# Modulation vectors computed as row dot products on the Vector engine from transposed weights, in place of per-partition accumulation and a PE reduction

A Trainium2 kernel in Tile, reviewed for correctness before it was run.

## The reference

~~~python
import math
import jax
import jax.numpy as jnp
from jax import lax
import numpy as np
D_MODEL = 1024
BATCH = 1
SEQ = 256
DEPTH = 2
GRID_W = 64
CTX_LEN = 256
EPS = 1e-6
NEG_INF = -1e30
N_MOD = 6
D_FF = 4 * D_MODEL
ROPE_BASE = 10000.0
HY_WIDTH = D_MODEL // 2
HY_SHORT = 3
HY_EMB = 33
HY_BANDS = (HY_EMB - 1) // 2
HY_HIDDEN = 64
HY_TARGET = 1e-2
HY_FAST_PCT = 0.3
HY_SLOW_PCT = 1.5
HY_MIN_DECAY = -math.log(HY_TARGET) / HY_SLOW_PCT
HY_MAX_DECAY = -math.log(HY_TARGET) / HY_FAST_PCT
ATT_HEADS = 8
ATT_KV_HEADS = 2
ATT_GROUP = ATT_HEADS // ATT_KV_HEADS
HEAD_DIM = 64
ATT_WIDTH = ATT_HEADS * HEAD_DIM
KV_WIDTH = ATT_KV_HEADS * HEAD_DIM
WINDOW = 128
BLOCK = 128
EV_IN = 3 * HY_WIDTH + ATT_WIDTH + 2 * KV_WIDTH
EV_OUT = HY_WIDTH + ATT_WIDTH
RET_HEADS = 4
RET_DK = D_MODEL // RET_HEADS
RET_DV = 2 * RET_DK
RET_CHUNK = 128
RET_QK = RET_HEADS * RET_DK
RET_V = RET_HEADS * RET_DV
OD_IN = 2 * RET_QK + 3 * RET_V
OD_OUT = RET_V
N_EVEN = (DEPTH + 1) // 2
N_ODD = DEPTH // 2
kernel_name = 'hybrid_hyena_swa_retention_dit'
def rms_norm(x, g):
    xf = x.astype(jnp.float32)
    y = xf * lax.rsqrt(jnp.mean(xf * xf, axis=-1, keepdims=True) + EPS)
    return (y * g.astype(jnp.float32)).astype(x.dtype)
def modulate(h, shift, scale):
    return h * (1 + scale) + shift
def sq_relu_mlp(h, w1, w2):
    return jnp.square(jax.nn.relu(h @ w1)) @ w2
def rotate_half(x, cos, sin):
    x1, x2 = jnp.split(x, 2, axis=-1)
    return jnp.concatenate([x1 * cos - x2 * sin, x2 * cos + x1 * sin], axis=-1)
def rope_2d(x, pos_row, pos_col):
    half, quarter = HEAD_DIM // 2, HEAD_DIM // 4
    inv = ROPE_BASE ** (-jnp.arange(quarter, dtype=jnp.float32) / quarter)
    parts = []
    for xa, pos in ((x[..., :half], pos_row), (x[..., half:], pos_col)):
        ang = pos[:, None] * inv[None, :]
        parts.append(rotate_half(xa, jnp.cos(ang)[:, None, :].astype(x.dtype), jnp.sin(ang)[:, None, :].astype(x.dtype)))
    return jnp.concatenate(parts, axis=-1)
def rope_1d(x, pos):
    inv = ROPE_BASE ** (-jnp.linspace(0.0, 1.0, RET_DK // 2, dtype=jnp.float32))
    ang = pos[:, None] * inv[None, :]
    return rotate_half(x, jnp.cos(ang), jnp.sin(ang))
def short_conv(u, w, b):
    L = u.shape[1]
    up = jnp.pad(u, ((0, 0), (1, 1), (0, 0)))
    return up[:, :L] * w[0] + up[:, 1:L + 1] * w[1] + up[:, 2:] * w[2] + b
def hyena_filter_freq(L, w1, b1, w2, b2, w3, freq, decay):
    f32 = jnp.float32
    t = (jnp.arange(L, dtype=f32) / L)[:, None]
    bands = jnp.linspace(1e-4, HY_BANDS - 1, HY_BANDS, dtype=f32)
    ang = 2.0 * math.pi * t * bands[None, :]
    z = jnp.concatenate([t, jnp.cos(ang), -jnp.sin(ang)], axis=-1)
    fr = freq.astype(f32)
    hid = jnp.sin(fr * (z @ w1.astype(f32) + b1.astype(f32)))
    hid = jnp.sin(fr * (hid @ w2.astype(f32) + b2.astype(f32)))
    h = (hid @ w3.astype(f32)).reshape(L, 2, HY_WIDTH)
    h = h * jnp.exp(-t[:, :, None] * jnp.abs(decay.astype(f32))[None])
    h_pos, h_neg = h[:, 0], h[1:, 1]
    norm = jnp.sqrt(jnp.sum(h_pos * h_pos, axis=0) + jnp.sum(h_neg * h_neg, axis=0))
    h_circ = jnp.concatenate([h_pos, jnp.zeros((1, HY_WIDTH), f32), h_neg[::-1]], axis=0) / norm
    return jnp.fft.rfft(h_circ, axis=0)
def hyena(u, conv_w, conv_b, bias, filt):
    L = u.shape[1]
    x0, x1, v = jnp.split(short_conv(u, conv_w, conv_b), 3, axis=-1)
    z = v * x1
    hf = hyena_filter_freq(L, *filt)
    zf = jnp.fft.rfft(z.astype(jnp.float32), n=2 * L, axis=1)
    y = jnp.fft.irfft(zf * hf[None], n=2 * L, axis=1)[:, :L].astype(z.dtype)
    return x0 * (y + z * bias)
def softmax_with_sink(s, sink):
    col = jnp.broadcast_to(sink, s.shape[:-1] + (1,))
    return jax.nn.softmax(jnp.concatenate([s, col], axis=-1), axis=-1)[..., :-1]
def latent_window_attention(q, k, v, k_c, v_c, sink):
    B, S = q.shape[:2]
    nb = S // BLOCK
    n_win = 3 * BLOCK
    scale = HEAD_DIM ** -0.5
    qb = q.reshape(B, nb, BLOCK, ATT_KV_HEADS, ATT_GROUP, HEAD_DIM)
    def band(t):
        tp = jnp.pad(t, ((0, 0), (BLOCK, BLOCK), (0, 0), (0, 0))).reshape(B, nb + 2, BLOCK, ATT_KV_HEADS, HEAD_DIM)
        return jnp.concatenate([tp[:, :-2], tp[:, 1:-1], tp[:, 2:]], axis=2)
    kw, vw = band(k), band(v)
    q_off = jnp.arange(BLOCK)[:, None]
    k_off = jnp.arange(n_win)[None, :] - BLOCK
    key_pos = jnp.arange(nb)[:, None, None] * BLOCK + k_off[None]
    valid = (jnp.abs(q_off - k_off) <= WINDOW)[None] & (key_pos >= 0) & (key_pos < S)
    s_loc = jnp.einsum('bnqkgd,bnskd->bkgnqs', qb, kw).astype(jnp.float32) * scale
    s_loc = jnp.where(valid, s_loc, NEG_INF)
    s_ctx = jnp.einsum('bnqkgd,bckd->bkgnqc', qb, k_c).astype(jnp.float32) * scale
    sink_b = sink.astype(jnp.float32).reshape(1, ATT_KV_HEADS, ATT_GROUP, 1, 1, 1)
    p = softmax_with_sink(jnp.concatenate([s_loc, s_ctx], axis=-1), sink_b).astype(v.dtype)
    o = (jnp.einsum('bkgnqs,bnskd->bnqkgd', p[..., :n_win], vw)
         + jnp.einsum('bkgnqc,bckd->bnqkgd', p[..., n_win:], v_c))
    return o.reshape(B, S, ATT_WIDTH)
def context_attention(q_c, k_c, v_c, sink):
    B, Lc = q_c.shape[:2]
    qg = q_c.reshape(B, Lc, ATT_KV_HEADS, ATT_GROUP, HEAD_DIM)
    s = jnp.einsum('bqkgd,bskd->bkgqs', qg, k_c).astype(jnp.float32) * HEAD_DIM ** -0.5
    p = softmax_with_sink(s, sink.astype(jnp.float32).reshape(1, ATT_KV_HEADS, ATT_GROUP, 1, 1)).astype(v_c.dtype)
    return jnp.einsum('bkgqs,bskd->bqkgd', p, v_c).reshape(B, Lc, ATT_WIDTH)
def even_mixer(h_c, h_l, w_in, w_out, conv_w, conv_b, hy_w1, hy_b1, hy_w2, hy_b2, hy_w3, hy_freq,
               hy_decay, hy_bias, sink, pos_row, pos_col, need_ctx_out):
    filt = (hy_w1, hy_b1, hy_w2, hy_b2, hy_w3, hy_freq, hy_decay)
    i_q = 3 * HY_WIDTH
    i_k = i_q + ATT_WIDTH
    i_v = i_k + KV_WIDTH
    def heads(p):
        B, L, _ = p.shape
        return (p[..., i_q:i_k].reshape(B, L, ATT_HEADS, HEAD_DIM),
                p[..., i_k:i_v].reshape(B, L, ATT_KV_HEADS, HEAD_DIM),
                p[..., i_v:].reshape(B, L, ATT_KV_HEADS, HEAD_DIM))
    p_l = h_l @ w_in
    p_c = h_c @ w_in
    q_l, k_l, v_l = heads(p_l)
    q_c, k_c, v_c = heads(p_c)
    q_l = rope_2d(q_l, pos_row, pos_col)
    k_l = rope_2d(k_l, pos_row, pos_col)
    y_l = jnp.concatenate([hyena(p_l[..., :i_q], conv_w, conv_b, hy_bias, filt),
                           latent_window_attention(q_l, k_l, v_l, k_c, v_c, sink)], axis=-1) @ w_out
    y_c = None
    if need_ctx_out:
        y_c = jnp.concatenate([hyena(p_c[..., :i_q], conv_w, conv_b, hy_bias, filt),
                               context_attention(q_c, k_c, v_c, sink)], axis=-1) @ w_out
    return y_c, y_l
def chunk_retention(q, k, v, state, log_gamma):
    B, H, L, _ = q.shape
    n = L // RET_CHUNK
    idx = jnp.arange(RET_CHUNK, dtype=jnp.float32)
    diff = idx[:, None] - idx[None, :]
    dmask = jnp.exp(jnp.where(diff >= 0, diff[None] * log_gamma[:, None, None], -jnp.inf))
    xi = jnp.exp((idx + 1)[None, :] * log_gamma[:, None])[..., None]
    zeta = jnp.exp((RET_CHUNK - 1 - idx)[None, :] * log_gamma[:, None])[..., None]
    g_chunk = jnp.exp(RET_CHUNK * log_gamma)[:, None, None]
    def to_chunks(t):
        return t.reshape(B, H, n, RET_CHUNK, t.shape[-1]).transpose(2, 0, 1, 3, 4)
    def step(R, inp):
        qn, kn, vn = inp
        inner = jnp.einsum('bhid,bhjd->bhij', qn, kn) * dmask
        o = jnp.einsum('bhij,bhje->bhie', inner, vn) + jnp.einsum('bhid,bhde->bhie', qn * xi, R)
        R = g_chunk * R + jnp.einsum('bhjd,bhje->bhde', kn * zeta, vn)
        return R, o
    state, o = lax.scan(step, state, (to_chunks(q), to_chunks(k), to_chunks(v)))
    return o.transpose(1, 2, 0, 3, 4).reshape(B, H, L, RET_DV), state
def retention_direction(q_c, k_c, v_c, q_l, k_l, v_l, log_gamma):
    B, H, Lc = q_c.shape[:3]
    Ll = q_l.shape[2]
    pos_c = jnp.arange(Lc, dtype=jnp.float32)
    pos_l = Lc + jnp.arange(Ll, dtype=jnp.float32)
    state0 = jnp.zeros((B, H, RET_DK, RET_DV), jnp.float32)
    o_c, state_c = chunk_retention(rope_1d(q_c, pos_c), rope_1d(k_c, pos_c), v_c, state0, log_gamma)
    o_l, _ = chunk_retention(rope_1d(q_l, pos_l), rope_1d(k_l, pos_l), v_l, state_c, log_gamma)
    return o_c, o_l
def head_rms(o):
    o = o * lax.rsqrt(jnp.mean(o * o, axis=-1, keepdims=True) + EPS)
    B, H, L, dv = o.shape
    return o.transpose(0, 2, 1, 3).reshape(B, L, H * dv)
def retention_mixer(h_c, h_l, w_in, w_out, log_rate, need_ctx_out):
    def split(p):
        B, L, _ = p.shape
        f32 = jnp.float32
        q = p[..., :RET_QK].reshape(B, L, RET_HEADS, RET_DK).transpose(0, 2, 1, 3).astype(f32)
        k = p[..., RET_QK:2 * RET_QK].reshape(B, L, RET_HEADS, RET_DK).transpose(0, 2, 1, 3).astype(f32) * RET_DK ** -0.5
        v = p[..., 2 * RET_QK:2 * RET_QK + RET_V].reshape(B, L, RET_HEADS, RET_DV).transpose(0, 2, 1, 3).astype(f32)
        g_f = p[..., 2 * RET_QK + RET_V:2 * RET_QK + 2 * RET_V]
        g_b = p[..., 2 * RET_QK + 2 * RET_V:]
        return q, k, v, g_f, g_b
    q_l, k_l, v_l, gf_l, gb_l = split(h_l @ w_in)
    q_c, k_c, v_c, gf_c, gb_c = split(h_c @ w_in)
    log_gamma = -jnp.exp(log_rate.astype(jnp.float32))
    def flip(t):
        return t[:, :, ::-1]
    of_c, of_l = retention_direction(q_c, k_c, v_c, q_l, k_l, v_l, log_gamma[0])
    ob_c, ob_l = retention_direction(flip(q_c), flip(k_c), flip(v_c), flip(q_l), flip(k_l), flip(v_l), log_gamma[1])
    def merge(o_f, o_b, g_f, g_b):
        y = jax.nn.silu(g_f) * head_rms(o_f).astype(g_f.dtype) + jax.nn.silu(g_b) * head_rms(o_b).astype(g_b.dtype)
        return y @ w_out
    y_l = merge(of_l, flip(ob_l), gf_l, gb_l)
    y_c = None
    if need_ctx_out:
        y_c = merge(of_c, flip(ob_c), gf_c, gb_c)
    return y_c, y_l
def setup_inputs(seed: int = 0) -> dict:
    key = jax.random.key(seed)
    ks = jax.random.split(key, 32)
    D = D_MODEL
    def nrm(k, shape, scale):
        return jax.random.normal(k, shape, jnp.float32) * scale
    hy_base = jnp.linspace(HY_MIN_DECAY, HY_MAX_DECAY, HY_WIDTH, dtype=jnp.float32)
    ret_base = -(5.0 + jnp.arange(RET_HEADS, dtype=jnp.float32)) * math.log(2.0)
    return {
        'x': nrm(ks[0], (BATCH, SEQ, D), 1.0),
        'c': nrm(ks[1], (BATCH, D), 1.0),
        'ctx': nrm(ks[2], (BATCH, CTX_LEN, D), 1.0),
        'c_ctx': nrm(ks[3], (D,), 1.0),
        'ada_w': nrm(ks[4], (DEPTH, D, N_MOD * D), 0.5 * D ** -0.5),
        'ada_b': nrm(ks[5], (DEPTH, N_MOD * D), 0.01),
        'norm_mix_g': 1.0 + nrm(ks[6], (DEPTH, D), 0.02),
        'norm_mlp_g': 1.0 + nrm(ks[7], (DEPTH, D), 0.02),
        'mlp_w1': nrm(ks[8], (DEPTH, D, D_FF), D ** -0.5),
        'mlp_w2': nrm(ks[9], (DEPTH, D_FF, D), D_FF ** -0.5),
        'ev_w_in': nrm(ks[10], (N_EVEN, D, EV_IN), D ** -0.5),
        'ev_w_out': nrm(ks[11], (N_EVEN, EV_OUT, D), EV_OUT ** -0.5),
        'hy_conv_w': nrm(ks[12], (N_EVEN, HY_SHORT, 3 * HY_WIDTH), HY_SHORT ** -0.5),
        'hy_conv_b': nrm(ks[13], (N_EVEN, 3 * HY_WIDTH), 0.02),
        'hy_w1': nrm(ks[14], (N_EVEN, HY_EMB, HY_HIDDEN), HY_EMB ** -0.5),
        'hy_b1': nrm(ks[15], (N_EVEN, HY_HIDDEN), 0.1),
        'hy_w2': nrm(ks[16], (N_EVEN, HY_HIDDEN, HY_HIDDEN), HY_HIDDEN ** -0.5),
        'hy_b2': nrm(ks[17], (N_EVEN, HY_HIDDEN), 0.1),
        'hy_w3': nrm(ks[18], (N_EVEN, HY_HIDDEN, 2 * HY_WIDTH), HY_HIDDEN ** -0.5),
        'hy_freq': 1.0 + nrm(ks[19], (N_EVEN, HY_HIDDEN), 0.1),
        'hy_decay': hy_base * (1.0 + nrm(ks[20], (N_EVEN, 2, HY_WIDTH), 0.05)),
        'hy_bias': nrm(ks[21], (N_EVEN, HY_WIDTH), 1.0),
        'attn_sink': nrm(ks[22], (N_EVEN, ATT_HEADS), 0.5),
        'od_w_in': nrm(ks[23], (N_ODD, D, OD_IN), D ** -0.5),
        'od_w_out': nrm(ks[24], (N_ODD, OD_OUT, D), OD_OUT ** -0.5),
        'ret_log_rate': ret_base + nrm(ks[25], (N_ODD, 2, RET_HEADS), 0.05),
        'final_g': 1.0 + nrm(ks[26], (D,), 0.02),
    }
def reference(x, c, ctx, c_ctx, ada_w, ada_b, norm_mix_g, norm_mlp_g, mlp_w1, mlp_w2,
              ev_w_in, ev_w_out, hy_conv_w, hy_conv_b, hy_w1, hy_b1, hy_w2, hy_b2, hy_w3, hy_freq,
              hy_decay, hy_bias, attn_sink, od_w_in, od_w_out, ret_log_rate, final_g):
    n_tok = x.shape[1]
    rows = n_tok // GRID_W
    grid_r, grid_c = jnp.meshgrid(jnp.arange(rows, dtype=jnp.float32),
                                  jnp.arange(GRID_W, dtype=jnp.float32), indexing='ij')
    pos_row = grid_r.reshape(-1)
    pos_col = grid_c.reshape(-1)
    c_act = jax.nn.silu(c)
    cc_act = jax.nn.silu(c_ctx)
    for i in range(DEPTH):
        need_ctx_out = i < DEPTH - 1
        mod_l = (c_act @ ada_w[i] + ada_b[i])[:, None, :]
        mod_c = cc_act @ ada_w[i] + ada_b[i]
        sh_a, sc_a, g_a, sh_m, sc_m, g_m = jnp.split(mod_l, N_MOD, axis=-1)
        csh_a, csc_a, cg_a, csh_m, csc_m, cg_m = jnp.split(mod_c, N_MOD, axis=-1)
        h_l = modulate(rms_norm(x, norm_mix_g[i]), sh_a, sc_a)
        h_c = modulate(rms_norm(ctx, norm_mix_g[i]), csh_a, csc_a)
        j = i // 2
        if i % 2 == 0:
            y_c, y_l = even_mixer(h_c, h_l, ev_w_in[j], ev_w_out[j], hy_conv_w[j], hy_conv_b[j],
                                  hy_w1[j], hy_b1[j], hy_w2[j], hy_b2[j], hy_w3[j], hy_freq[j],
                                  hy_decay[j], hy_bias[j], attn_sink[j], pos_row, pos_col, need_ctx_out)
        else:
            y_c, y_l = retention_mixer(h_c, h_l, od_w_in[j], od_w_out[j], ret_log_rate[j], need_ctx_out)
        x = x + g_a * y_l
        x = x + g_m * sq_relu_mlp(modulate(rms_norm(x, norm_mlp_g[i]), sh_m, sc_m), mlp_w1[i], mlp_w2[i])
        if need_ctx_out:
            ctx = ctx + cg_a * y_c
            ctx = ctx + cg_m * sq_relu_mlp(modulate(rms_norm(ctx, norm_mlp_g[i]), csh_m, csc_m), mlp_w1[i], mlp_w2[i])
    return rms_norm(x, final_g)
_drawn_inputs = setup_inputs
def setup_inputs(seed=0):
    import zlib
    import numpy as np
    out = dict(_drawn_inputs(seed))
    spreads = {}
    factors = {'norm_mix_g': 3.505,
     'norm_mlp_g': 15.06,
     'hy_conv_b': 4.22,
     'attn_sink': 8.0,
     'final_g': 21.186,
     'od_w_in': 4.47,
     'od_w_out': 4.481,
     'ret_log_rate': 8.0}
    for name, (base, spread) in spreads.items():
        noise = np.random.default_rng([zlib.crc32(name.encode()), seed]).standard_normal(out[name].shape)
        drawn = base * np.exp(spread * noise) if base else spread * noise
        out[name] = jnp.asarray(drawn.astype(out[name].dtype))
    for name, factor in factors.items():
        out[name] = (out[name] * factor).astype(out[name].dtype)
    return out
~~~

## The kernel before

This version passed the check below.

Parts that the change does not touch are left out, as marked.

~~~python
import math
from contextlib import nullcontext
import numpy as np
import concourse.bass as bass
import concourse.tile as tile
from concourse import mybir
F32 = mybir.dt.float32
F32R = mybir.dt.float32r
BF16 = mybir.dt.bfloat16
AF = mybir.ActivationFunctionType
ALU = mybir.AluOpType
AX = mybir.AxisListType
P = 128
D = 1024
KT = 8
SEQ = 256
TOK = 512
D_FF = 4096
EPS = 1e-6
GRID_W = 64
HY = 512
NFREQ = 256
NEG = -1e30
TWO_PI = 2.0 * math.pi
MAGIC = 1.5 * 2.0**23
RET_HEADS = 4
MLP1_TAGS = ((("qh", "ql"), ("kh0", "kl0")), (("kh1", "kl1"), ("vh", "vl")))
PRIO = 400
NORM_PRIO = 700
START_PRIO = 2000
T2_MLP, T2_EVEN, T2_ODD = 8, 8, 6
EVEN_MORE = 1
SINE2 = 1
W_AT = 3
ORDER = (0, 4, 1, 5, 2, 3)
SLOT0 = (2, 2, 2)
SLOTS = ((1, 1, 1, 1, 0, 2), (1, 1, 1, 1, 1, 1), (1, 1, 1, 1, 1, 1), (1, 1, 1, 2, 1, 1))
SPREAD2 = 2
SH_A, SC_A, G_A, SH_M, SC_M, G_M = range(6)
PAR = {}
# ... lines 41 to 48 left out
N_PAR = _n
CST = {}
# ... lines 51 to 54 left out
N_CST = _n
# ... lines 56 to 104 left out
class Build:
# ... lines 106 to 127 left out
    def psm(self):
        return self.ps.tile([P, 512], F32, tag="m", name="psm", bufs=3)
    def psa(self):
        return self.ps.tile([P, 512], F32, tag="a", name="psa", bufs=3)
    def four(self):
        return [self.psm(), self.psm(), self.psm(), self.psa()]
    def psd(self):
        return self.ps.tile([P, 512], F32, tag="d", name="psd", bufs=1)
    def psn(self):
        return self.ps.tile([P, 512], F32, tag="n", name="psn", bufs=1)
    def t2(self, n=512):
        return self.tmp2.tile([P, n], F32, tag="t2", name="t2", bufs=self.n_t2)
    def nq(self):
        return self.tmp.tile([P, 512], F32, tag="nq", name="nq", bufs=4)
    def raw(self, src):
        t = self.wp.tile([P, 1024], F32, tag="raw", name="raw", bufs=5)
        self.last_dma = self.nc.sync.dma_start(t, src).ins
        return t
    def unit_raw(self):
        src = self.raw(self.I["w"][self.unit_made])
        self.unit_made += 1
        return src
    def make_unit(self, src=None):
        with self.tc.high_priority(PRIO):
            src = src or self.unit_raw()
            hi = self.wp.tile([P, 1024], F32R, tag="wh", name="wh", bufs=3)
            lo = self.wp.tile([P, 1024], F32R, tag="wl", name="wl", bufs=3)
            self.S.copy(hi, src)
            self.lo(lo, src, hi)
        return hi, lo
    def make_ahead(self):
# ... lines 159 to 164 left out
    def ada_mm(self, ps, kt, j, n, rhs):
        self.PE.matmul(
            ps[32 * j : 32 * j + 32, 0:n], lhsT=self.csil[:, kt, :], rhs=rhs,
            start=kt == 0, stop=kt == 7, tile_position=(0, 32 * j),
        )
    def ada_out(self, layer, ps, n, runs):
        sb = self.tmp.tile([P, n], F32, tag="ad", name="ad", bufs=1)
        self.S.copy(sb, ps[:, 0:n])
        yield 1
        nb = n // P
        ps2 = ps
        for b in range(nb):
            self.PE.transpose(ps2[:, P * b : P * b + P], sb[:, P * b : P * b + P], self.ident)
        src = ps2[:, 0:n].rearrange("p (b j x) -> p j b x", b=nb, j=4)
        for vec, kt, nk, f in runs:
            nj = nk // nb
            m = self.mod[layer][:, vec, kt : kt + nk]
            p0 = PAR[f"ada_b{layer}"][0] + 8 * vec + kt
            bias = self.par[:, p0 : p0 + nk].rearrange("p (j b) -> p j b", b=nb).unsqueeze(3).to_broadcast([P, nj, nb, 2])
            self.tt(m.rearrange("p (j b) i -> p j b i", b=nb), src[:, f // nb : f // nb + nj, :, 0:2], bias, ALU.add)
            if vec in (SC_A, SC_M):
                g0 = PAR[("mix_g" if vec == SC_A else "mlp_g") + str(layer)][0] + kt
                g = self.par[:, g0 : g0 + nk].unsqueeze(2).to_broadcast([P, nk, 2])
                self.V.scalar_tensor_tensor(m, m, 1.0, g, op0=ALU.add, op1=ALU.mult)
    def ada_first(self, fg):
        raws = []
        for c in range(4):
            raws.append(self.raw(self.I["ada0"][fg, c]))
            if c == W_AT:
                self.first_raw = self.unit_raw()
        self.last_load = self.last_dma
        ps = self.psd() if fg % 2 == 0 else self.psa()
        for c in range(4):
            for h in range(2):
                for j in range(4):
                    self.ada_mm(ps, 2 * c + h, j, P, raws[c][:, 512 * h + P * j : 512 * h + P * j + P])
            if c < 3:
                yield 1
        for _ in self.ada_out(0, ps, P, [(SH_A, 2 * fg, 2, 0), (SC_A, 2 * fg, 2, 2)]):
            yield 1
        yield 1
    def ada(self, layer, *vecs):
        ps = self.psd()
        n = 256 * len(vecs)
        for kt in range(KT):
            raws = [self.raw(self.I["ada"][layer, v, kt]) for v in vecs]
            for j in range(4):
                c = j * n
                self.ada_mm(ps, kt, j, n, raws[c // 1024][:, c % 1024 : c % 1024 + n])
            if kt == KT - 1:
                for x in self.ada_out(layer, ps, n, [(v, 0, 8, 8 * i) for i, v in enumerate(vecs)]):
                    yield x
            yield
    def ada_v(self, layer, vec, n):
        acc = [self.tmp2.tile([P, 1024], F32, tag="ac", name="ac", bufs=2) for _ in range(n)]
        for kt in range(KT):
            src = self.raw(self.I["ada"][layer, vec, kt])
            for i, a in enumerate(acc):
                c = self.csil[:, kt, i : i + 1]
                if kt:
                    self.V.scalar_tensor_tensor(a, src, c, a, op0=ALU.mult, op1=ALU.add)
                else:
                    self.V.tensor_scalar(a, src, c, None, op0=ALU.mult)
            yield
        ps = self.psd()
        for j in range(4):
            for i, a in enumerate(acc):
                self.PE.matmul(
                    ps[32 * j : 32 * j + 32, 0:256], lhsT=self.sel[:, i], rhs=a[:, 256 * j : 256 * j + 256],
                    start=i == 0, stop=i == n - 1, tile_position=(0, 32 * j),
                )
        for x in self.ada_out(layer, ps, 256, [(vec, 0, 8, 0)]):
            yield x
            yield x
    def more(self, n=1):
        for _ in range(n):
            while self.adas:
                try:
                    if next(self.adas[0]):
                        return
                    break
                except StopIteration:
                    self.adas.pop(0)
    def all_adas(self):
        while self.adas:
            self.more()
    def square(self, kt, g):
        sq = self.nq()
        self.S.activation(sq[:, g], self.res[:, kt, g], AF.Square)
        return sq
    def sums(self, T, n):
        acc = self.nq()
        g = slice(0, T)
        first = self.square(0, g)
        for kt in range(1, n):
            sq = self.square(kt, g)
            self.tt(acc[:, g], (first if kt == 1 else acc)[:, g], sq[:, g], ALU.add)
        return acc
    def rstd(self, acc, n, g, psr):
        rs = self.rstd_first(acc, n, g)
        self.across(rs, (g.stop - g.start) // P, psr[:, g], self.nq())
        return psr[:, g]
    def rstd_first(self, acc, n, g):
        return self.inv_sqrt(self.rstd_sums(self.rstd_parts(acc, n, g), g), (g.stop - g.start) // P, D)
    def rstd_parts(self, acc, n, g):
        for kt in range(n, KT - 1):
            sq = self.square(kt, g)
            self.tt(acc[:, g], acc[:, g], sq[:, g], ALU.add)
        return [acc] + ([self.square(KT - 1, g)] if n < KT else [])
    def rstd_sums(self, parts, g, ps=None):
        nt = (g.stop - g.start) // P
        ps = self.psa() if ps is None else ps
        for i, x in enumerate(parts):
            for t in range(nt):
                ts = slice(g.start + t * P, g.start + t * P + P)
# ... lines 280 to 283 left out
    def diagonal(self, rs, n, dg):
        dg = dg[:, : n * P]
        self.tt(
            dg.rearrange("p (t j) -> p t j", t=n),
            self.ident.unsqueeze(1).to_broadcast([P, n, P]),
            rs.unsqueeze(2).to_broadcast([P, n, P]), ALU.mult,
        )
        return dg
    def inv_sqrt(self, x, n, count, eps=EPS):
        V = self.V
        v, r, a = (self.small.tile([P, 4], F32, tag=f"nw{i}", name="nw")[:, :n] for i in range(3))
# ... lines 295 to 301 left out
    def modulated(self, layer, sh, sc, psr, h, kts, g, new):
        mod = self.mod[layer]
        parts = []
        for kt in kts:
            t = new()
            for i in range(2):
                s = slice(max(g.start, SEQ * i), min(g.stop, SEQ * i + SEQ))
                if s.start < s.stop:
                    parts.append((kt, t, s, mod[:, sc, kt, i : i + 1], mod[:, sh, kt, i : i + 1]))
        for kt, t, s, a, b in parts:
            r = psr[:, s.start - g.start : s.stop - g.start]
            self.V.scalar_tensor_tensor(t[:, s], self.res[:, kt, s], a, r, op0=ALU.mult, op1=ALU.mult)
            self.last_act = self.S.activation(h[kt][0][:, s], t[:, s], AF.Identity, bias=b).ins
            self.los.append((h[kt], t, s, b))
            self.lows(2)
# ... lines 317 to 320 left out
    def norm_late(self, layer, sh, sc, h, part):
        lat = slice(0, SEQ)
        mod = self.mod[layer]
        dg = self.nq()
        self.V.memset(dg[:, SEQ : SEQ + 2], 1.0 / P)
        for i, (hi, lo) in enumerate(self.h_whole):
            x, y = (z.rearrange("p (k t) -> p k t", k=4)[:, :, SEQ:] for z in (hi, lo))
            shift = mod[:, sh, 4 * i : 4 * i + 4, :]
            self.S.copy(x, shift)
            self.lo(y, shift, x)
        with self.tc.high_priority(NORM_PRIO):
            for kt in range(KT):
                r, c = self.res[:, kt, lat], mod[:, sc, kt, 0:1]
                self.S.activation(h[kt][0][:, lat], r, AF.Copy, scale=c)
                self.V.scalar_tensor_tensor(h[kt][1][:, lat], r, c, h[kt][0][:, lat].bitcast(F32), op0=ALU.mult, op1=ALU.subtract)
        acc = self.sums(SEQ, 6)
        with self.tc.manual_schedule(engines={mybir.EngineType.PE}):
# ... lines 338 to 345 left out
            self.rms = self.tmp2.tile([P, SEQ + 2], F32, tag="diff", name="rms", bufs=1)
            with self.tc.high_priority(NORM_PRIO):
                self.S.copy(self.rms, ps[:, : SEQ + 2])
    def norm_proj(self, layer, sh, sc, h, part):
        lat, ctx = slice(0, SEQ), slice(SEQ, TOK)
        acc, both, late = self.begun
        prio = lambda: self.tc.high_priority(NORM_PRIO)
        def mod(g, *kts, flush=False):
            with prio():
                self.modulated(layer, sh, sc, both if g is lat else other, h, kts, g, self.nq if flush else self.t2)
                if flush:
                    self.lows()
        with self.tc.manual_schedule(engines=self.engines):
# ... lines 359 to 368 left out
            part(1, lat, (0,))
            mod(lat, 4, 5, flush=True)
            with prio():
                other = self.psa()[:, ctx]
                self.mm(other, self.ones, dg, True, True)
            part(1, lat, (1,))
            mod(ctx, 0, 1)
            part(2, lat, (0, 1))
            mod(ctx, 2, 3)
            part(0, ctx, (0, 1))
            mod(ctx, 4, 5)
            part(1, ctx, (0, 1))
            mod(lat, 6, 7)
            part(2, ctx, (0, 1))
            with prio():
                self.lows()
            self.make_ahead()
            mod(ctx, 6, 7, flush=True)
            part(3, lat, (0, 1))
            self.make_ahead()
            part(3, ctx, (0, 1))
    def split(self, pool, tag, src, n):
        hi = pool.tile([P, n], F32R, tag=tag, name="hi")
        lo = pool.tile([P, n], F32R, tag=tag, name="lo")
        self.S.copy(hi, src)
        self.lo(lo, src, hi)
        return hi, lo
    def add_res(self, ps, layer, vec, m, g):
        for i in range(2):
            s = slice(max(g.start, SEQ * i), min(g.stop, SEQ * i + SEQ))
            if s.start < s.stop:
                r = self.res[:, m, s]
                self.V.scalar_tensor_tensor(r, ps[:, s], self.mod[layer][:, vec, m, i : i + 1], r, op0=ALU.mult, op1=ALU.add)
    def split_part(self, h, pss):
        us = {}
# ... lines 404 to 417 left out
    def proj_k(self, h, pss, kts, first, last, u=None, x0=0, ms=range(4)):
        wh, wl = u or self.unit()
        for x, kt in enumerate(kts):
            for m in ms:
                c = (x + x0) * 512 + m * 128
                self.mm3(pss[m], (wh[:, c : c + 128], wl[:, c : c + 128]), h[kt], first and x == 0, last and x == len(kts) - 1)
    def proj_a(self, h, T, ps=None, u=None, g=None, kts=range(8), first=0, last=7):
# ... lines 425 to 430 left out
        return ps
    def tail(self, h, T, layer, vec, ms):
        lat, ctx = slice(0, SEQ), slice(SEQ, TOK)
        acc = self.sums(TOK, 6)
        us = [self.unit(1) for _ in ms]
        pss = [self.psm() for _ in ms]
        both = self.psn()[:, lat]
        prio = lambda: self.tc.high_priority(NORM_PRIO)
        with self.tc.manual_schedule(engines=self.engines):
            self.proj_a(h, T, pss[0], us[0], lat)
            with prio():
                self.add_res(pss[0], layer, vec, ms[0], lat)
            self.make_ahead()
            self.proj_a(h, T, pss[1], us[1], lat)
            with prio():
                self.add_res(pss[1], layer, vec, ms[1], lat)
            self.proj_a(h, T, pss[0], us[0], ctx, kts=range(4))
            with prio():
                rs = self.rstd_first(acc, 6, lat)
                dg = self.diagonal(rs, 2, self.nq())
            self.proj_a(h, T, pss[0], us[0], ctx, kts=range(4, 8))
            self.add_res(pss[0], layer, vec, ms[0], ctx)
            self.proj_a(h, T, pss[1], us[1], ctx, kts=range(5))
            with prio():
                self.mm(both, self.ones, dg, True, True)
            self.make_ahead()
            self.proj_a(h, T, pss[1], us[1], ctx, kts=range(5, 8))
        self.begun = acc, both, lambda: self.add_res(pss[1], layer, vec, ms[1], ctx)
    def mlp(self, layer, T, spread=0, pool=None):
        tc = self.tc
        with nullcontext(pool) if pool else tc.tile_pool(name="mlp", bufs=1, reuse_waits="tile") as pool:
            if layer == 0:
                self.tmp2, self.n_t2 = pool, T2_MLP
            TW = T if layer == 0 else T + 2
            h = self.h_tiles(pool, TW)
            self.T = T
            first = self.four()
            part = self.split_part(h, first)
            if layer == 0:
                self.norm_proj(layer, SH_M, SC_M, h, part)
            else:
                self.norm_late(layer, SH_M, SC_M, h, part)
            hid = {}
            end = self.last_mm
            def evac(g, m, ps):
                if m == 0:
                    tags = [("hh", "hl")] * 2 if layer == 0 else MLP1_TAGS[g % 2]
                    hid[g] = [[pool.tile([P, 4 * T], F32R, tag=x, name="hid", bufs=1 if layer else 4) for x in pair] for pair in tags]
                hh, hl = hid[g][m // 4]
                sl = slice((m % 4) * T, (m % 4) * T + T)
                q = self.t2()
                if layer == 0:
                    r = self.t2()
                    self.S.activation(r[:, :T], ps[:, :T], AF.Relu)
                    self.tt(q[:, :T], r[:, :T], r[:, :T], ALU.mult)
                else:
                    self.tt(q[:, :TW], ps[:, :TW], self.rms, ALU.mult)
                def rest():
                    if layer:
                        self.S.activation(q[:, :T], q[:, :T], AF.Relu, bias=q[:, T : T + 1])
                        self.S.activation(q[:, :T], q[:, :T], AF.Square)
                    self.S.copy(hh[:, sl], q[:, :T])
                    self.lo(hl[:, sl], q[:, :T], hh[:, sl])
                return rest
            def w1(g):
                m0 = 0
                if g == 0:
                    m0 = 4
                    for rest in [evac(g, m, ps) for m, ps in enumerate(first)]:
                        rest()
                for m in range(m0, 8):
                    evac(g, m, self.proj_a(h, TW, self.psa() if layer and g == 0 and m < 6 else None))()
                    with self.tc.issue_after(end), self.tc.issue_after(self.last_lo):
                        self.more(spread)
            def w2(g):
# ... lines 506 to 513 left out
                for m in range(6 if g == 3 else 8):
                    self.add_res(self.proj_a(hs, T), layer, G_M, m, slice(0, T))
                    self.more(SPREAD2 - m % 2)
                if g == 3:
                    self.all_adas()
                    self.tail(hs, T, layer, G_M, (6, 7))
            w1(0)
            for g in range(1, 4):
# ... lines 522 to 524 left out
    def h_tiles(self, pool, T):
        h = []
        self.h_whole = []
        for i in range(2):
            hh = pool.tile([P, 4 * T], F32R, tag=f"hx{i}", name="hx")
            hl = pool.tile([P, 4 * T], F32R, tag=f"hy{i}", name="hy")
# ... lines 531 to 533 left out
    def sine(self, o, ps, n, par):
        V = self.V
        fr, b = par
        a = self.t2()[: 64, :n]
        k = self.t2()[: 64, :n]
        V.tensor_scalar(a, ps, b, fr, op0=ALU.add, op1=ALU.mult)
        yield
        V.tensor_scalar(k, a, 1.0 / TWO_PI, MAGIC, op0=ALU.mult, op1=ALU.add)
        yield
        V.tensor_scalar(k, k, MAGIC, None, op0=ALU.subtract)
        yield
        c1 = 6.28125
        c2 = float(np.float32(np.round((TWO_PI - c1) * 2**21) / 2**21))
        c3 = float(np.float32(TWO_PI - c1 - c2))
        for c in (c1, c2, c3):
            V.scalar_tensor_tensor(a, k, -c, a, op0=ALU.mult, op1=ALU.add)
            yield
        lim = 3.1415925
        V.tensor_scalar(a, a, lim, -lim, op0=ALU.min, op1=ALU.max)
        self.S.activation(o, a, AF.Sin)
    def filter_loads(self, pool):
        nc, I = self.nc, self.I
        self.hp = pool.tile([64, 384], F32, tag="c2", name="hyp")
        nc.sync.dma_start(self.hp, I["hyp"])
        row = pool.tile([1, 1536], F32, tag="pt", name="row")
        nc.sync.dma_start(row, I["hyrow"])
        for i in range(4):
            nc.sync.dma_start(self.res[:, 2 * i : 2 * i + 2], I["x"][:, 2 * i : 2 * i + 2])
        w3 = pool.tile([64, 1024], F32, tag="pt", name="w3")
        self.filter_in = w3, row
    def start(self, pool, h):
        tc, nc, V, S, G = self.tc, self.nc, self.V, self.S, self.G
        hp, (w3, row) = self.hp, self.filter_in
        everything = slice(0, TOK)
        engines = {mybir.EngineType.PE, mybir.EngineType.Activation, mybir.EngineType.DVE}
        b1, b2, fr = (self.par[:64, PAR["hy"][0] + i : PAR["hy"][0] + i + 1] for i in range(3))
        t0 = CST["tneg"][0]
        hid = pool.tile([64, 512], F32, tag="c2", name="hid")
        dexp = pool.tile([P, 2, 2, 512], F32, tag="zt", name="dexp")
        ht = self.ht = pool.tile([P, 2, 2, 512], F32, tag="zt", name="ht")
# ... lines 574 to 577 left out
        with tc.manual_schedule(engines=engines):
# ... lines 579 to 584 left out
            def table(f):
                S.activation(self.small.tile([P, 4], F32, tag="pre", name="pre")[:, 0:1], self.eps, f)
# ... lines 587 to 678 left out
    def filter_norm(self, pool):
# ... lines 680 to 692 left out
        eo = pool.tile([P, 2, 2, 512], F32, tag="zt", name="eo")
# ... lines 694 to 697 left out
    def filter(self, pool):
# ... lines 699 to 702 left out
        self.hr = pool.tile([P, 2, 512], F32, tag="hr", name="hr")
        self.hi = pool.tile([P, 2, 512], F32, tag="hi", name="hi")
        self.hn = pool.tile([P, 512], F32, tag="hn", name="hn")
# ... lines 706 to 750 left out
    def even(self):
        tc, nc, V, S, G, I = self.tc, self.nc, self.V, self.S, self.G, self.I
        with tc.tile_pool(name="even", bufs=1, reuse_waits="tile") as pool0:
            class Sized:
                bufs = {"c2": 10, "zt": 2, "x0": 1, "y": 4, "pt": 4}
                def tile(self, shape, dt, tag, name):
                    return pool0.tile(shape, dt, tag=tag, name=name, bufs=self.bufs.get(tag, 1))
            pool = Sized()
            self.tmp2, self.n_t2 = pool0, T2_EVEN
            self.rope = pool.tile([P, 2, SEQ], F32, tag="rope", name="rope")
            self.mask = pool.tile([P, 2, P], BF16, tag="mask", name="mask")
            self.identb = pool.tile([P, P], BF16, tag="identb", name="identb")
            self.dft_raw = pool.tile([P, 2, 2, 256], F32, tag="x0", name="dftraw")
            hy = [pool.tile([P, 2048], F32R, tag="y", name="hy") for _ in range(4)]
# ... lines 765 to 783 left out
            vz = pool.tile([P, 4, P], F32, tag="v", name="v")
            later = []
            def turn(i, z):
                if not zt:
                    zt.extend(pool.tile([P, 4, 512], F32R, tag="zt", name="zt") for _ in range(2))
# ... lines 789 to 795 left out
            def item(n):
# ... lines 797 to 814 left out
                else:
                    if x0 is None:
                        x0 = pool.tile([P, 4, 512], F32, tag="x0", name="x0")
# ... lines 818 to 823 left out
            with tc.manual_schedule(engines={mybir.EngineType.PE}):
# ... lines 825 to 848 left out
                def spectrum(g, ft):
                    if ft == 0:
                        Y[g] = [pool.tile([P, 2, 2, 512], F32R, tag="y", name="y") for _ in range(2)]
# ... lines 852 to 867 left out
                def spectra():
                    raw = self.raw(I["dft2"])
                    tabs.extend(pool.tile([P, 1024], F32R, tag="pt", name="dft") for _ in range(2))
# ... lines 871 to 904 left out
            S.activation(self.small.tile([P, 4], F32, tag="pre", name="pre"), self.last_sm, AF.Sqrt)
# ... lines 906 to 919 left out
            ch = pool.tile([P, 4, 512], F32R, tag="zt", name="ch")
            cl = pool.tile([P, 4, 512], F32R, tag="zt", name="cl")
# ... lines 922 to 945 left out
    def attention(self, pool, t, k, vz, cat):
        V, S = self.V, self.S
        half = [slice(64 * u, 64 * u + 64) for u in range(2)]
        e = [[], []]
        st = [[self.small.tile([P, 4], F32, tag=f"at{i}", name="at", bufs=4) for i in range(4)] for _ in range(2)]
# ... lines 951 to 993 left out
        def turn(x):
            if not turned:
                turned.extend(pool.tile([P, 6, SEQ], F32, tag="pt", name="pt") for _ in range(2))
# ... lines 997 to 1022 left out
    def odd(self, stop=False):
        tc, nc, V, S, G, I = self.tc, self.nc, self.V, self.S, self.G, self.I
        with tc.tile_pool(name="odd", bufs=1, reuse_waits="tile") as pool:
            self.tmp2, self.n_t2 = pool, T2_ODD
            h = self.h_tiles(pool, TOK)
            rope = pool.tile([P, 6, SEQ], F32, tag="rope", name="rope1")
            nc.sync.dma_start(rope, I["rope1"])
            diff = pool.tile([P, 2, 512], F32, tag="diff", name="diff")
            nc.sync.dma_start(diff, I["diff"])
            tri = pool.tile([P, 2, P], F32, tag="tri", name="tri")
            nc.sync.dma_start(tri, I["tri"])
            lg = pool.tile([P, 8], F32, tag="lg", name="lg")
# ... lines 1035 to 1051 left out
            def heads_qk(hd):
# ... lines 1053 to 1060 left out
                qh = pool.tile([P, 2, 2, SEQ], F32R, tag="qh", name="qh")
                ql = pool.tile([P, 2, 2, SEQ], F32R, tag="ql", name="ql")
                k = [
                    (pool.tile([P, 2, TOK], F32R, tag=f"kh{d}", name="kh"), pool.tile([P, 2, TOK], F32R, tag=f"kl{d}", name="kl"))
# ... lines 1065 to 1083 left out
            def values():
# ... lines 1085 to 1093 left out
                vh = pool.tile([P, 4, 512], F32R, tag="vh", name="vh")
                vl = pool.tile([P, 4, 512], F32R, tag="vl", name="vl")
# ... lines 1096 to 1099 left out
            def scores(hd, q, k):
                out = []
                for d in range(2):
                    E = self.t2()
# ... lines 1104 to 1111 left out
                    sh = pool.tile([P, 896], F32R, tag=f"sh{d}", name="sh")
                    sl = pool.tile([P, 896], F32R, tag=f"sl{d}", name="sl")
# ... lines 1114 to 1128 left out
            def gates():
                sg = pool.tile([P, 2, 2, 512], F32, tag="sg", name="sg")
# ... lines 1131 to 1147 left out
            def outs(s, v, sg):
                for t in range(2):
                    ss = self.small.tile([P, 4], F32, tag="ss", name="ss")[:, :2]
                    pso = []
                    for d in range(2):
                        ps = self.psn() if t and d else self.psa()
                        pso.append(ps)
                        bl = place[d][t]
                        for n, (kt, c) in enumerate(bl):
                            self.mm3(ps, (s[d][0][:, c : c + P], s[d][1][:, c : c + P]), (v[0][:, kt], v[1][:, kt]), n == 0, n == len(bl) - 1)
                        junk = self.t2()
                        S.activation(junk, ps, AF.Square, accum_out=ss[:, d : d + 1])
                    r = self.inv_sqrt(ss, 2, 512)
                    for d in range(2):
                        V.scalar_tensor_tensor(sg[:, d, t], pso[d], r[:, d : d + 1], sg[:, d, t], op0=ALU.mult, op1=ALU.mult)
                    self.tt(sg[:, 0, t], sg[:, 0, t], sg[:, 1, t], ALU.add, G)
            def yt(sg):
                yh = pool.tile([P, 4, SEQ], F32R, tag="yh", name="yth", bufs=2)
                yl = pool.tile([P, 4, SEQ], F32R, tag="yl", name="ytl", bufs=2)
                for t in range(2):
                    ps = self.psa()
                    for b in range(4):
                        self.PE.transpose(ps[:, b * P : b * P + P], sg[:, 0, t, b * P : b * P + P], self.ident)
                    src = ps.rearrange("p (b c) -> p b c", b=4)
                    ts = slice(t * P, t * P + P)
                    S.copy(yh[:, :, ts], src)
                    self.lo(yl[:, :, ts], src, yh[:, :, ts])
                return yh, yl
            def od_out(y, mps=range(4)):
                for mp in mps:
# ... lines 1178 to 1183 left out
                    for x in range(2):
                        m = 2 * mp + x
                        r = self.res[:, m, :SEQ]
                        V.scalar_tensor_tensor(r, ps[:, x * SEQ : x * SEQ + SEQ], self.mod[1][:, G_A, m, 0:1], r, op0=ALU.mult, op1=ALU.add)
            y = {}
            for hd in range(RET_HEADS):
# ... lines 1190 to 1200 left out
            self.all_adas()
            with tc.manual_schedule(engines={mybir.EngineType.PE}):
                od_out(y[2], range(3))
                last = yt(sg)
# ... lines 1205 to 1225 left out
    def run(self, stop=None):
        tc, nc, V, S, G, I = self.tc, self.nc, self.V, self.S, self.G, self.I
        from contextlib import ExitStack
        with ExitStack() as es:
            self.keep = es.enter_context(tc.tile_pool(name="keep", bufs=1))
            self.small = es.enter_context(tc.tile_pool(name="small", bufs=2))
            self.tmp = es.enter_context(tc.tile_pool(name="tmp", bufs=1))
            self.wp = es.enter_context(tc.tile_pool(name="wp", bufs=3))
            self.ps = es.enter_context(tc.tile_pool(name="ps", bufs=4, space=bass.MemoryType.PSUM))
            keep = self.keep
            self.first_prio = ExitStack()
            self.first_prio.enter_context(tc.high_priority(START_PRIO))
            self.par = keep.tile([P, N_PAR], F32, tag="par", name="par")
            nc.sync.dma_start(self.par, I["par"])
            self.cst = keep.tile([P, N_CST], F32, tag="cst", name="cst")
            nc.sync.dma_start(self.cst, I["cst"])
            self.ident = self.cst[:, CST["ident"][0] : CST["ident"][1]]
            self.res = keep.tile([P, KT, TOK], F32, tag="res", name="res")
            self.ones = keep.tile([P, P], F32, tag="ones", name="ones")
            V.memset(self.ones, 1.0)
            self.eps = keep.tile([P, 1], F32, tag="eps", name="eps")
            V.memset(self.eps, EPS)
            self.csil = keep.tile([P, KT, 32], F32, tag="csil", name="csil")
            V.memset(self.csil, 0.0)
            self.sel = keep.tile([P, 2, 32], F32, tag="sel", name="sel")
            V.memset(self.sel, 0.0)
            for i in range(2):
                V.memset(self.sel[:, i, i : i + 1], 1.0)
            self.nsink = keep.tile([P, 8], F32, tag="nsink", name="nsink")
            s0 = PAR["sink"][0]
            V.tensor_scalar(self.nsink, self.par[:, s0 : s0 + 8], -1.0, None, op0=ALU.mult)
            self.mod = [keep.tile([P, 6, KT, 2], F32, tag=f"mod{i}", name="mod") for i in range(2)]
            self.even()
            self.dump("res0", self.res)
            if stop == "even":
                return
            self.adas = [self.ada_v(0, G_M, 2)] + [self.ada_v(1, v, 2) for v in (SH_A, SC_A)] + [self.ada_v(1, v, 1) for v in (G_A, SH_M, SC_M, G_M)]
            self.mlp(0, TOK, 1)
            self.dump("res1", self.res)
            if stop == "mlp0":
                return
            self.odd(stop == "odd")
            self.dump("res2", self.res)
    def final(self, hs):
        lat = slice(0, SEQ)
        f0 = PAR["fin_g"][0]
        banks = [[self.psa(), self.psa()], [self.psa(), self.psn()]]
        scaled = {}
        sums = self.psd()
        def product(m):
            ps = self.proj_a(hs, SEQ)
            with self.tc.high_priority(NORM_PRIO):
                self.add_res(ps, 1, G_M, m, lat)
        def scale(m):
            with self.tc.high_priority(NORM_PRIO):
                scaled[m] = self.t2(SEQ)
                g = self.par[:, f0 + m : f0 + m + 1]
                if m < 7:
                    self.S.activation(scaled[m], self.res[:, m, lat], AF.Copy, scale=g)
                else:
                    self.V.tensor_scalar(scaled[m], self.res[:, m, lat], g, None, op0=ALU.mult)
        def turn(m):
            for t in range(2):
                c = (m % 4) * P
                self.PE.transpose(banks[t][m // 4][:, c : c + P], scaled[m][:, t * P : t * P + P], self.ident)
        with self.tc.manual_schedule(engines={mybir.EngineType.PE}):
            for m in range(6):
                product(m)
                scale(m)
                if m > 1:
                    turn(m - 2)
            acc = self.sums(SEQ, 6)
            product(6)
            scale(6)
# ... lines 1300 to 1302 left out
            with self.tc.high_priority(NORM_PRIO):
                parts = self.rstd_parts(acc, 6, lat)
            scale(7)
            turn(6)
            sums = self.rstd_sums(parts, lat, sums)
            turn(7)
        with self.tc.high_priority(NORM_PRIO):
            rs = self.inv_sqrt(sums, 2, D)
            for t in range(2):
                y = self.wp.tile([P, 1024], F32, tag="raw", name="y", bufs=5)
                for i in range(2):
# ... lines 1314 to 1316 left out
                    else:
                        self.V.tensor_scalar(o, banks[t][i], r, None, op0=ALU.mult)
                    (self.nc.sync if i == 0 else self.nc.scalar).dma_start(self.out[t, :, 512 * i : 512 * i + 512], o)
def constants():
    f4 = np.float32
# ... lines 1322 to 1335 left out
    Sn[:, 0] = (-1.0) ** t
    c["dft"] = np.stack([x.astype(f4).reshape(2, P, 256).transpose(1, 0, 2) for x in (C, Sn)], 1)
    kn = ks.copy()
    kn[0] = 256
# ... lines 1340 to 1353 left out
    sg = np.where(d % 32 < 16, -1.0, 1.0)[:, None]
    c["rope2"] = np.stack([np.cos(ang), sg * np.sin(ang)], 1).astype(f4)
    inv = (f4(10000.0) ** (-np.linspace(0.0, 1.0, 128, dtype=f4))).astype(np.float64)
    r = []
    for pos in (tok, tok - 256, -(256 + tok)):
        ang = inv[:, None] * pos[None, :]
        r += [np.cos(ang), np.sin(ang)]
    c["rope1"] = np.stack(r, 1).astype(f4)
    i, j = np.arange(P)[:, None], np.arange(P)[None, :]
    c["mask2"] = np.concatenate([np.where(j <= i, 0.0, NEG), np.where(j >= i, 0.0, NEG)], 1).astype(f4)
    cc = np.arange(512)[None, :]
    c["diff"] = np.stack([np.maximum(cc - i, 0), np.maximum(i + 384 - cc, 0)], 1).astype(f4)
    c["tri"] = np.stack([j >= i, j <= i], 1).astype(f4)
    return c
def arrange(a):
    f = {}
    def feat(v):
        return np.asarray(v).reshape(-1, P).T
    x = np.concatenate([a["x"][0], a["ctx"][0]], 0)
    f["x"] = np.ascontiguousarray(x.T.reshape(KT, P, TOK).transpose(1, 0, 2))
    aw = a["ada_w"].reshape(2, KT, P, 6, 1024)
    f["ada"] = np.ascontiguousarray(aw.transpose(0, 3, 1, 2, 4))
    first = aw[0][:, :, [SH_A, SC_A]].reshape(4, 2, P, 2, 4, 256)
    f["ada0"] = np.ascontiguousarray(first.transpose(4, 0, 2, 1, 3, 5)).reshape(4, 4, P, 1024)
    par = np.zeros((P, N_PAR), np.float32)
    def put(name, v):
        par[:, PAR[name][0] : PAR[name][1]] = v
    put("cc", np.stack([feat(a["c"][0]), feat(a["c_ctx"])], 2).reshape(P, 16))
    for i in range(2):
        put(f"mix_g{i}", feat(a["norm_mix_g"][i]))
        put(f"mlp_g{i}", feat(a["norm_mlp_g"][i]))
        put(f"ada_b{i}", feat(a["ada_b"][i]))
    put("fin_g", feat(a["final_g"]))
    put("conv_w", feat(a["hy_conv_w"][0].reshape(-1)))
    put("conv_b", feat(a["hy_conv_b"][0]))
    put("sink", np.tile(a["attn_sink"], (P, 1)))
    put("rate", np.tile(a["ret_log_rate"][0].reshape(1, 8), (P, 1)))
    par[:64, PAR["hy"][0] : PAR["hy"][1]] = np.stack([a["hy_b1"][0], a["hy_b2"][0], a["hy_freq"][0]], 1)
    f["par"] = par
    c = constants()
    hyp = np.zeros((64, 384), np.float32)
# ... lines 1395 to 1397 left out
    f["hyp"] = hyp
    f["w3"] = np.ascontiguousarray(a["hy_w3"][0])
    f["hyrow"] = np.concatenate([a["hy_decay"][0].reshape(-1), a["hy_bias"][0].reshape(-1)])[None]
    f.update({k: np.ascontiguousarray(v) for k, v in c.items()})
    wo = a["ev_w_out"][0]
    rows = [*range(512)]
# ... lines 1404 to 1408 left out
    }
    mats = {k: v.reshape(-1, P, v.shape[1]) for k, v in mats.items()}
    units = unit_list()
    w = np.empty((len(units), P, 1024), np.float32)
    for n, (name, kts, cols) in enumerate(units):
        m = mats[name][list(kts)]
        if cols[-1] - cols[0] == len(cols) - 1:
            m = m[:, :, cols[0] : cols[-1] + 1]
        else:
            m = m[:, :, list(cols)]
        w[n] = m.transpose(1, 0, 2).reshape(P, 1024)
    f["w"] = w
    return f
def kernel(**inputs):
# ... lines 1423 to 1426 left out
    I = {
        n: nc.dram_tensor(f"in_{n}", v.shape, mybir.dt.from_np(v.dtype), kind="ExternalInput").ap()
        for n, v in arrays.items()
    }
    out = nc.dram_tensor("out", (2, P, D), F32, kind="ExternalOutput").ap()
    with tile.TileContext(nc, schedule_with_timeline_sim=True) as tc:
        Build(tc, I, out).run()
    r = run_bass_kernel_spmd(nc, [{f"in_{n}": v for n, v in arrays.items()}], core_ids=[0])
    return np.asarray(r.results[0]["out"]).reshape(1, SEQ, D)
~~~

## The change

The adaptive modulation vectors that are made during the first MLP used to be built as running sums on the Vector engine, collapsed by selector matmuls and transposed back through PSUM. The new `ada_rows` stores the weights output-feature-major (`adat`), keeps silu(c) and silu(c_ctx) broadcast on all partitions in `cond`, and lets one multiply with `accum_out` write each modulation value straight into its place in `mod`. Bias and gain are then applied in place to the whole vector. This removes the selector matmuls, the PSUM bank, the transposes and the evacuation copy from the background work.

~~~diff
--- before.py
+++ after.py
@@ -214,29 +214,25 @@
             if kt == KT - 1:
                 for x in self.ada_out(layer, ps, n, [(v, 0, 8, 8 * i) for i, v in enumerate(vecs)]):
                     yield x
             yield
-    def ada_v(self, layer, vec, n):
-        acc = [self.tmp2.tile([P, 1024], F32, tag="ac", name="ac", bufs=2) for _ in range(n)]
+    def ada_rows(self, layer, vec, n):
         for kt in range(KT):
-            src = self.raw(self.I["ada"][layer, vec, kt])
-            for i, a in enumerate(acc):
-                c = self.csil[:, kt, i : i + 1]
-                if kt:
-                    self.V.scalar_tensor_tensor(a, src, c, a, op0=ALU.mult, op1=ALU.add)
-                else:
-                    self.V.tensor_scalar(a, src, c, None, op0=ALU.mult)
-            yield
-        ps = self.psd()
-        for j in range(4):
-            for i, a in enumerate(acc):
-                self.PE.matmul(
-                    ps[32 * j : 32 * j + 32, 0:256], lhsT=self.sel[:, i], rhs=a[:, 256 * j : 256 * j + 256],
-                    start=i == 0, stop=i == n - 1, tile_position=(0, 32 * j),
+            src = self.raw(self.I["adat"][layer, vec, kt])
+            for i in range(n):
+                junk = self.tmp2.tile([P, 1024], F32, tag="ac", name="ac", bufs=2)
+                self.V.scalar_tensor_tensor(
+                    junk, src, 1.0, self.cond[:, i], op0=ALU.mult, op1=ALU.mult, accum_out=self.mod[layer][:, vec, kt, i : i + 1]
                 )
-        for x in self.ada_out(layer, ps, 256, [(vec, 0, 8, 0)]):
-            yield x
-            yield x
+            if kt < KT - 1:
+                yield
+        m = self.mod[layer][:, vec, :, 0:n]
+        p0 = PAR[f"ada_b{layer}"][0] + 8 * vec
+        self.tt(m, m, self.par[:, p0 : p0 + 8].unsqueeze(2).to_broadcast([P, KT, n]), ALU.add)
+        if vec in (SC_A, SC_M):
+            g0 = PAR[("mix_g" if vec == SC_A else "mlp_g") + str(layer)][0]
+            self.V.scalar_tensor_tensor(m, m, 1.0, self.par[:, g0 : g0 + 8].unsqueeze(2).to_broadcast([P, KT, n]), op0=ALU.add, op1=ALU.mult)
+        yield
     def more(self, n=1):
         for _ in range(n):
             while self.adas:
                 try:
@@ -460,8 +456,10 @@
         tc = self.tc
         with nullcontext(pool) if pool else tc.tile_pool(name="mlp", bufs=1, reuse_waits="tile") as pool:
             if layer == 0:
                 self.tmp2, self.n_t2 = pool, T2_MLP
+                self.cond = pool.tile([P, 2, 1024], F32, tag="cond", name="cond")
+                self.nc.sync.dma_start(self.cond, self.I["ccrow"])
             TW = T if layer == 0 else T + 2
             h = self.h_tiles(pool, TW)
             self.T = T
             first = self.four()
@@ -471,8 +469,11 @@
             else:
                 self.norm_late(layer, SH_M, SC_M, h, part)
             hid = {}
             end = self.last_mm
+            if layer == 0:
+                with tc.issue_after(self.last_act):
+                    self.S.activation(self.cond, self.cond, AF.Silu)
             def evac(g, m, ps):
                 if m == 0:
                     tags = [("hh", "hl")] * 2 if layer == 0 else MLP1_TAGS[g % 2]
                     hid[g] = [[pool.tile([P, 4 * T], F32R, tag=x, name="hid", bufs=1 if layer else 4) for x in pair] for pair in tags]
@@ -1246,21 +1247,17 @@
             self.eps = keep.tile([P, 1], F32, tag="eps", name="eps")
             V.memset(self.eps, EPS)
             self.csil = keep.tile([P, KT, 32], F32, tag="csil", name="csil")
             V.memset(self.csil, 0.0)
-            self.sel = keep.tile([P, 2, 32], F32, tag="sel", name="sel")
-            V.memset(self.sel, 0.0)
-            for i in range(2):
-                V.memset(self.sel[:, i, i : i + 1], 1.0)
             self.nsink = keep.tile([P, 8], F32, tag="nsink", name="nsink")
             s0 = PAR["sink"][0]
             V.tensor_scalar(self.nsink, self.par[:, s0 : s0 + 8], -1.0, None, op0=ALU.mult)
             self.mod = [keep.tile([P, 6, KT, 2], F32, tag=f"mod{i}", name="mod") for i in range(2)]
             self.even()
             self.dump("res0", self.res)
             if stop == "even":
                 return
-            self.adas = [self.ada_v(0, G_M, 2)] + [self.ada_v(1, v, 2) for v in (SH_A, SC_A)] + [self.ada_v(1, v, 1) for v in (G_A, SH_M, SC_M, G_M)]
+            self.adas = [self.ada_rows(0, G_M, 2)] + [self.ada_rows(1, v, 2) for v in (SH_A, SC_A)] + [self.ada_rows(1, v, 1) for v in (G_A, SH_M, SC_M, G_M)]
             self.mlp(0, TOK, 1)
             self.dump("res1", self.res)
             if stop == "mlp0":
                 return
@@ -1371,9 +1368,11 @@
         return np.asarray(v).reshape(-1, P).T
     x = np.concatenate([a["x"][0], a["ctx"][0]], 0)
     f["x"] = np.ascontiguousarray(x.T.reshape(KT, P, TOK).transpose(1, 0, 2))
     aw = a["ada_w"].reshape(2, KT, P, 6, 1024)
-    f["ada"] = np.ascontiguousarray(aw.transpose(0, 3, 1, 2, 4))
+    f["ada"] = np.ascontiguousarray(aw[0:1].transpose(0, 3, 1, 2, 4))
+    f["adat"] = np.ascontiguousarray(aw.reshape(2, 1024, 6, KT, P).transpose(0, 2, 3, 4, 1))
+    f["ccrow"] = np.tile(np.stack([a["c"][0], a["c_ctx"]])[None], (P, 1, 1))
     first = aw[0][:, :, [SH_A, SC_A]].reshape(4, 2, P, 2, 4, 256)
     f["ada0"] = np.ascontiguousarray(first.transpose(4, 0, 2, 1, 3, 5)).reshape(4, 4, P, 1024)
     par = np.zeros((P, N_PAR), np.float32)
     def put(name, v):
~~~

## The check

The check is the build for the chip, then a run in the instruction-level simulator with its race detector on. The run must end, and the outputs must be finite and agree with the reference within bounds. The ways it can end:

A. it passes
B. a data race: two accesses to the same memory (SBUF, PSUM or DRAM) that nothing orders, a PSUM bank conflict among them
C. a semaphore race: a wait that different increments can meet, or an increment or clear that is not ordered with a wait and can change what the wait sees
D. deadlock or hang: instructions wait on each other for ever, whether the build finds the cycle, the simulator stops, or the run times out
E. NaN or inf turns up in an output or on the way
F. wrong values: finite, but they differ from the reference by more than the check allows
G. a read of memory that was never written or still holds another tile's data, or an access out of bounds
H. the build refuses the kernel: no space, an operand or instruction that the hardware rules do not allow, or a check of the builder such as low-precision accumulation
I. the chip stops the program with an error

## The review, before the run

**Layout.** `aw.reshape(2, 1024, 6, KT, P).transpose(0, 2, 3, 4, 1)` makes `adat[layer, vec, kt]` a [P, 1024] block. Row p holds the weights of feature 128·kt + p, which is how `res`, `par` and `mod` number features. `ccrow` is [P, 2, 1024] in the same input order. Safe.

**The dot product.** `junk = (src * 1.0) * cond[:, i]` with `accum_out` into a [P, 1] fp32 slot should give the sum along the free dimension. The one doubt is the builder's reduction semantics for this instruction.

**Ordering of `cond`.** The DMA writes it, ACT applies Silu in place, and DVE reads it, all on one Tile tile, so dependencies are tracked. `issue_after(self.last_act)` only points backwards. All generators are drained by `self.all_adas()` in `w2(3)` at the latest, before the pool closes. Safe.

**Junk slots.** The `ac` tag has two buffers, and each `junk` tile in them is written once and never read. DVE runs in order, so no cycle arises. `raw` keeps its 5 slots and one load per trip.

**Space.** The layer 0 MLP pool holds 32 KiB h, 64 KiB hid, 16 KiB t2, 8 KiB ac and 8 KiB cond, 128 KiB in all. The visible tags of the `even` pool already exceed 130 KiB over the same outer pools. It fits.

**Inputs.** `I["ada"]` now holds layer 0 only. Layer 1 is served by `ada_rows`, and the visible uses of `sel` are gone.

**Steps.** Each generator takes 7 + 1 yields, and `all_adas` finishes whatever remains.

**Coverage of `mod`.** This deserves the least trust. The tile is `[P, 6, KT, 2]`, and no visible line initialises it. The old `ada_out` always wrote both condition columns (`src[..., 0:2]`). With n = 1, the zero column of `sel` made the second one 0 + bias. The new code writes only `i in range(n)`, and the bias add covers only `[:, vec, :, 0:n]`.

For layer 1, `G_A, SH_M, SC_M, G_M` run with n = 1, so their column 1 is never written. The readers are:
- `G_A` in `od_out`: `m, 0:1`. Safe.
- `SC_M` in `norm_late`: `kt, 0:1`. Safe.
- `G_M` in `add_res` over 0:256: at i = 1 the slice is 256:256 and is skipped. Safe.
- `SH_M` in `norm_late`: `shift = mod[:, sh, 4 * i : 4 * i + 4, :]`, shape [P, 4, 2]. This reads both columns.

The first such reader is `self.S.copy(x, shift)`, then `self.lo(y, shift, x)`. They fill columns 256 and 257 of each 258-wide h tile. Half of what is read, `mod[1][:, SH_M, kt, 1]` for every kt, was never stored. `mod1` lives in `keep` with its own tag and one buffer, so no earlier tile leaves finite bytes there.

The simulator fills those bytes with NaN. If the read were let through, they would reach h column 257, the W1 matmuls (`proj_a(h, TW, ...)`) and `self.tt(q[:, :TW], ps[:, :TW], self.rms, ALU.mult)`. Columns of the moving operand are independent, and `rest` takes only `q[:, :T]` and `bias=q[:, T : T + 1]`, column 256. The final output would therefore stay finite.

The failure is the read itself, caught either as a read of unwritten memory or as NaN on the way. Only a check that looked at nothing but the output would let it pass. Writing the second column, or reading only column 0, would close the hole.

**Numerics.** fp32 sums of 1024 products, comparable to before. Safe.

Chances: A 9%, B 1%, C 1%, D 2%, E 31%, F 4%, G 47%, H 4%, I 1%.

Forecast: G

## The result

The version read memory that it had not written, or went out of bounds.

~~~text
RuntimeError: Attempt to read data for sbuf tensor mod_84 (id: 14) accessed memory that's partially uninitialized
~~~

## The repair

A later version passed the same check. Against the failing version:

~~~diff
--- before.py
+++ after.py
@@ -1246,18 +1246,19 @@
             V.memset(self.ones, 1.0)
             self.eps = keep.tile([P, 1], F32, tag="eps", name="eps")
             V.memset(self.eps, EPS)
             self.csil = keep.tile([P, KT, 32], F32, tag="csil", name="csil")
             V.memset(self.csil, 0.0)
             self.nsink = keep.tile([P, 8], F32, tag="nsink", name="nsink")
             s0 = PAR["sink"][0]
             V.tensor_scalar(self.nsink, self.par[:, s0 : s0 + 8], -1.0, None, op0=ALU.mult)
             self.mod = [keep.tile([P, 6, KT, 2], F32, tag=f"mod{i}", name="mod") for i in range(2)]
+            G.memset(self.mod[1], 0.0)
             self.even()
             self.dump("res0", self.res)
             if stop == "even":
                 return
             self.adas = [self.ada_rows(0, G_M, 2)] + [self.ada_rows(1, v, 2) for v in (SH_A, SC_A)] + [self.ada_rows(1, v, 1) for v in (G_A, SH_M, SC_M, G_M)]
             self.mlp(0, TOK, 1)
             self.dump("res1", self.res)
             if stop == "mlp0":
                 return
~~~

## Why

**The fault.** The tile `mod` is `[P, 6, KT, 2]`, and its last index selects the condition: 0 for the latent, 1 for the context. The new `ada_rows` stores only the columns it is asked for. The dot products go to `accum_out=self.mod[layer][:, vec, kt, i : i + 1]` for `i in range(n)`, and the bias and gain work on `m = self.mod[layer][:, vec, :, 0:n]`. The list in `run` calls it with `n = 1` for `(G_A, SH_M, SC_M, G_M)` of layer 1. Column 1 of those four vectors, 4 × 8 = 32 values per partition, is therefore never stored.

The old code stored both columns even for one condition. With `n = 1` only `self.sel[:, 0]` was used, whose columns other than 0 are zero, so the second condition's row came out as 0. `ada_out` then took columns `0:2` of the last axis of `src` and added the bias to both. Column 1 held a meaningless but defined number. Dropping `ada_out` from this path dropped that side effect.

**The read.** Most visible readers of the four vectors take column 0 only: `od_out` uses `m, 0:1`, `norm_late` uses `mod[:, sc, kt, 0:1]`, and `add_res` over tokens 0 to 256 gets the empty slice 256:256 for `i = 1` and skips it. The exception is in `norm_late`: `shift = mod[:, sh, 4 * i : 4 * i + 4, :]`, called with `SH_M`. It reads [P, 4, 2], half of it written and half not. The readers are `self.S.copy(x, shift)` and then `self.lo(y, shift, x)`. A read that is half written fits the tool's words: it "accessed memory that's partially uninitialized", in a tensor called `mod_84`.

**The repair.** Its one added line, `G.memset(self.mod[1], 0.0)`, writes every byte of the layer 1 tile and stands before `self.even()` in the code. Later `accum_out` writes replace the columns in use, and Tile orders the overlapping writes. Only `mod[1]` is filled and the version then passed, which settles which of the two `mod` tiles the message meant.

**Cure or silence.** On the visible lines it is a cure. Column 1 of `shift` lands in column 257 of each 258-wide slice of the h tiles, where `TW = T + 2` and T is 256. W1 is computed for all 258 columns, but `rest` uses only `q[:, :T]` and `bias=q[:, T : T + 1]`, that is columns 0 to 256. Column 257 is padding, so zero serves as well as any defined value. The version before fed a different number there, the bias alone, and also passed. The memset clears more than the reader needs, since only column 1 of `SH_M` is visibly read.

**Not settled.** The message names a tensor, not an instruction or an index. Some lines that could read `mod` are left out, so the copy in `norm_late` is identified by the code and not by the message.

## On a chip

On the visible lines the fault would do no harm on a chip: whatever bytes lie in column 1 reach only column 257 of the W1 product, which `rest` never uses. This rests on the code and on the Trainium skill's page "TensorE: Matmul & The Clock Gate", by which `rhs` streams through the array one column at a time; nothing was run on a chip.

## The review in hindsight

The review named the cause and the letter. The deciding step was to list every reader of the vectors made with n = 1 and compare its slice with the columns written, ending at "`SH_M` in `norm_late`: `shift = mod[:, sh, 4 * i : 4 * i + 4, :]`, shape [P, 4, 2]. This reads both columns." It also found why the old version was safe: `sel` and `src[..., 0:2]` had filled the second column without anyone asking for it. Following the bad value to column 257 and seeing it discarded was what separated an objection to the read from wrong values.

One suggested remedy is too short. "Writing the second column, or reading only column 0, would close the hole." The second half needs a further change, such as column 0 broadcast over both padding columns or readers narrowed to 257 columns. If only column 256 of h were written, column 257 would be left unfilled by this code, and `proj_a(h, TW, ...)` would still read it.

## What to carry to other kernels

When a change replaces a producer, compare the bytes the new one writes with the bytes the old one wrote, not only with the values that are wanted. Padding columns and a second condition can be filled as a by-product. Then list every reader of the buffer and check its slice against the new writes, above all readers that end in a bare `:`. Under this check a value discarded later must still be written if a copy such as `self.S.copy(x, shift)` reads it; here a memset of the layer 1 tile, placed right after its creation, did that.
